# A change to a kernel

A Trainium2 kernel in raw Bass. Each change is traced through the code before it is run; then its result is given, and at the end why.

## The inputs

From the reference program:

~~~python
D_MODEL = 1024
BATCH = 1
SEQ = 512
DEPTH = 2
CHUNK = 64
N_MIXERS = 2
N_RWKV = (DEPTH + 1) // 2
N_MLSTM = DEPTH // 2
EPS = 1e-6
NEG = -1e30
RW_HEAD = 64
RW_HEADS = D_MODEL // RW_HEAD
LORA_W = 64
LORA_A = 64
LORA_G = 160
RW_SEGS = (D_MODEL, LORA_W, D_MODEL, D_MODEL, LORA_A, LORA_G)
RW_IN = sum(RW_SEGS)
GN_EPS = 64e-5
ML_HEADS = 8
ML_QK = D_MODEL // 2 // ML_HEADS
ML_V = D_MODEL // ML_HEADS
ML_QKW = 2 * ML_HEADS * ML_QK
ML_VW = ML_HEADS * ML_V
ML_IN = ML_QKW + 2 * ML_VW + 2 * ML_HEADS
CONV_W = 4
GATE_CAP = 15.0
D_FF = -(-(8 * D_MODEL) // (3 * 256)) * 256
N_RET_LAYERS = (DEPTH + 1) // 2
N_MLA_LAYERS = DEPTH // 2
ROPE_BASE = 10000.0
NORM_EPS = 1e-6
RET_HEADS = 4
RET_QK_DIM = D_MODEL // RET_HEADS
RET_V_DIM = 2 * RET_QK_DIM
RET_WIDTH = RET_HEADS * RET_V_DIM
RET_CHUNK = 128
MLA_HEADS = 16
MLA_NOPE = 128
MLA_ROPE = 64
MLA_V = 128
Q_LORA = 3 * D_MODEL // 4
KV_LORA = D_MODEL // 4
MLA_WIDTH = MLA_HEADS * MLA_V
Q_BLOCK = 128
PLE_DIM = 256
def setup_inputs(seed=0):
    out = dict(first_inputs(seed))
    for name, value in second_inputs(seed + 1).items():
        if name != "x":
            out[name + "_2"] = value
    return out
def setup_inputs(seed=0):
    import zlib
    import numpy as np
    out = dict(_drawn_inputs(seed))
    spreads = {}
    factors = {'rw_w2': 8.0,
     'rw_a0': 7.294,
     'rw_k_k': 6.302,
     'rw_k_a': 4.843,
     'rw_gn_w': 5.672,
     'rw_gn_b': 7.45,
     'ml_conv_b': 8.0,
     'ml_b_i': 23.401,
     'ml_hn_w': 4.421,
     'post_norm_g_2': 2.753,
     'ret_gn_g_2': 3.352,
     'mla_q_norm_g_2': 5.86,
     'mla_kv_norm_g_2': 3.603}
    for name, (base, spread) in spreads.items():
        noise = np.random.default_rng([zlib.crc32(name.encode()), seed]).standard_normal(out[name].shape)
        drawn = base * np.exp(spread * noise) if base else spread * noise
        out[name] = __import__('jax').numpy.asarray(drawn.astype(out[name].dtype))
    for name, factor in factors.items():
        out[name] = (out[name] * factor).astype(out[name].dtype)
    return out
~~~

## The kernel

This version passes the check below. Parts that the changes do not touch are left out, as marked.

~~~python
from contextlib import ExitStack
import numpy as np
import concourse.bass as bass
from concourse import mybir
F32 = mybir.dt.float32
F32R = mybir.dt.float32r
I32 = mybir.dt.int32
ALU = mybir.AluOpType
ACT = mybir.ActivationFunctionType
AX_X = mybir.AxisListType.X
P = 128
T = 512
D = 1024
KD = D // P
FF = 2816
# ... lines 16 to 41 left out
        self.sem, self.n = sem, 0
# ... lines 43 to 60 left out
class Chip:
    def __init__(self, nc, ctx, io):
# ... lines 63 to 77 left out
        self.ident = self.keep("ident", [P, P])
# ... lines 79 to 86 left out
        self.bank = [ctx.enter_context(nc.psum_tensor(f"bank{n}", [P, 512], F32)) for n in range(8)]
# ... lines 88 to 144 left out
    def keep_warm(self, pe, n, bank=7):
        for _ in range(n):
            pe.matmul(self.bank[bank][:, 0:P], self.ident[:, :], self.ones[:, :], start=True, stop=True)
# ... lines 148 to 157 left out
    def pe_features(self, pe, b0, u0, n, kt, rhs, before=None, split=None):
# ... lines 159 to 200 left out
    def pe_tokens(self, pe, b0, u0, n, kt, lhs, before=None, split=None, between=None):
# ... lines 202 to 236 left out
    def pe_long(self, pe, b0, u0, tiles, halves, kt, rhs, before=None, split=None):
# ... lines 238 to 273 left out
    def __init__(self, chip, b0, n, offset=None):
# ... lines 275 to 293 left out
    def wait(self, pe, b, i=0):
# ... lines 295 to 299 left out
    def __init__(self, chip, src, dst, tiles, gain, shift=None, bank=4, rstd=None, squares=None,
                 high=None, low=None, rooted=False, summed=False):
# ... lines 302 to 307 left out
        self.gain, self.shift, self.bank = gain, shift, chip.bank[bank]
# ... lines 309 to 364 left out
        sem = self.scaled[0] if self.shift or self.high else self.normed[0]
# ... lines 366 to 387 left out
class Step:
    def __init__(self, chip, name, results, tally=None):
        tally = tally or chip.step_tally()
        self.name, self.sem, self.base = name, tally.sem, tally.take(results)
    def of(self, k):
        return self.base + k + 1
# ... lines 394 to 396 left out
        self.sem = tally.sem
# ... lines 398 to 402 left out
        chip.entries[chip.phase] = self
class Tail:
# ... lines 405 to 414 left out
        chip.tail = self
# ... lines 416 to 436 left out
    def tensor(self, pe):
# ... lines 438 to 449 left out
        for j in range(T // P):
            mm = pe.matmul(c.bank[5][:, tok(j)], self.cols[:, j:j + 1].to_broadcast([P, P]), c.ident[:, :],
# ... lines 452 to 484 left out
        chip.entries[chip.phase] = self
# ... lines 486 to 491 left out
class RawTail:
# ... lines 493 to 499 left out
        chip.tail = self
    def next(self):
        return self.c.entries[self.phase + 1]
    def tile_scalar(self, act, n):
        nxt, S = self.next(), len(self.scales)
        self.ready(act, n)
        act.activation(nxt.high(n), self.c.x[:, n, :], ACT.Copy, scale=nxt.gain(n)).then_inc(nxt.rounded.sem, 1)
        for i, scale in enumerate(self.scales):
# ... lines 508 to 512 left out
        nxt, S = self.next(), len(self.scales)
# ... lines 514 to 524 left out
    def sums(self, pe, first):
        S = len(self.scales)
        for i in range(S):
            pe.wait_ge(self.added.sem, self.added.of(S * (KD - 3) + i))
            pe.matmul(self.c.bank[first + i][:, :], self.c.ones[:, :], self.acc[:, i, :], start=True, stop=False)
            pe.wait_ge(self.squared.sem, self.squared.of(S * (KD - 1) + i))
            pe.matmul(self.c.bank[first + i][:, :], self.c.ones[:, :], self.sq[:, i, (KD - 1) % 2, :],
# ... lines 532 to 547 left out
def ada_finish(chip, dve, first, last, biased, one_plus):
    dve.tensor_tensor(chip.mod[:, first:last], chip.mod[:, first:last], chip.v("ada_b")[:, first:last], ALU.add)\
       .then_inc(biased.sem, 1)
    dve.wait_ge(biased.sem, biased.of(0))
    for n in range(KD, 96, 24):
        if first <= n < last:
# ... lines 554 to 560 left out
class Rwkv:
    def __init__(self, chip):
# ... lines 563 to 571 left out
        chip.floor = chip.top
        self.grown, self.kept = PerPair(chip, "grown", 2, named=True), PerPair(chip, "kept", 1, named=True)
        self.keyed, self.s_mm = PerPair(chip, "keyed", 4, named=True), PerPair(chip, "s_mm", 4, named=True)
# ... lines 575 to 577 left out
        self.row_slots = [chip.over("ada_slot", [P, 2, D], F32, chip.ring_offset + 4 * SLOT * n) for n in (1, 3)]
# ... lines 579 to 581 left out
def sum_heads(chip, pe, out, n, products, cols=slice(0, T)):
# ... lines 583 to 585 left out
def spread_heads(chip, pe, out, n, rows):
    g, col = head_group(n), 32 * (n % 4) + 2 * (n // 4)
    for h in range(2):
        mm = pe.matmul(out[h * HEAD:(h + 1) * HEAD, :], chip.ident[g, col + h:col + h + 1].to_broadcast([32, HEAD]),
# ... lines 590 to 602 left out
def key(f, dve, p, keys, keys_free):
# ... lines 604 to 615 left out
def row_weights(chip, t):
    if t < 2 * KD:
        return chip.io["first"][6 + t // 2, :, t % 2 * D:(t % 2 + 1) * D]
# ... lines 619 to 632 left out
def rwkv_project(chip):
    chip.limit = SBUF
# ... lines 635 to 666 left out
    order = {s: n for n, s in enumerate("rkwavg")}
    rounds = {s: n for n, s in enumerate("rkv")}
# ... lines 669 to 681 left out
    part, mixed = Step(chip, "rw_part", 6 * KD), Step(chip, "rw_mixed", 6 * KD)
# ... lines 683 to 689 left out
    first, zeroed = Step(chip, "rw_first", 1), Step(chip, "rw_zeroed", 1)
# ... lines 691 to 697 left out
    def tensor(pe):
# ... lines 699 to 728 left out
        for j in range(T // P):
            mm = pe.matmul(chip.bank[4][:, tok(j)], rstd_cols[:, j:j + 1].to_broadcast([P, P]), chip.ident[:, :],
# ... lines 731 to 736 left out
        def first(k, n):
            return three(pe, chip.pair(u_r + n // 2)[n % 2][:, :], parts[n // 2], k, slice(n % 2 * P, (n % 2 + 1) * P),
                         moving("r")(k), k == 0, k == KD - 1)
        for k in range(KD - 2):
            ready("r")(k)
            for n in range(4):
# ... lines 743 to 745 left out
                first(k, n)
# ... lines 747 to 750 left out
        for n in range(4):
            for k in range(KD - 2, KD):
                if n == 0:
                    ready("r")(k)
                mm = first(k, n)
# ... lines 756 to 759 left out
        def head_sums(bank, products, step, half, done):
# ... lines 761 to 763 left out
            mm.then_inc(done.sem, 1)
# ... lines 765 to 775 left out
        for k in range(KD):
            for j, s in enumerate("wa"):
# ... lines 778 to 932 left out
    def vector(dve):
# ... lines 934 to 1023 left out
        dve.memset(f.e[:, :, 0:1], 1.0).then_inc(first.sem, 1)
# ... lines 1025 to 1043 left out
        dve.wait_ge(first.sem, first.of(0))
        dve.wait_ge(chain.sem, chain.of(3 * KD - 1))
        dve.wait_ge(bonus.sem, bonus.of(KD - 1))
        for n in range(2):
            key(f, dve, n, f.first_keys[n], lambda: chip.wait_tile(dve, b_v + 1 + n, 1))
# ... lines 1049 to 1054 left out
    def sync(sp, phase):
        x = chip.io["x"].rearrange("(k p) t -> p k t", p=P)
        sp.dma_start(chip.c_row[:, :], chip.io["c"].to_broadcast([P, D])).then_inc(c_in.sem, 16)
# ... lines 1058 to 1060 left out
        for n in range(2):
            sp.dma_start(w_first[:, n, :], chip.io["first"][n]).then_inc(w_in[n].sem, 16)
        for i in range(4):
            chip.load(sp, b_sh + i)
            sp.dma_start(scales[i // 2][:, i % 2, :], chip.io["first"][2 + i]).then_inc(scale_in[i].sem, 16)
# ... lines 1066 to 1079 left out
    def __init__(self, chip, name, per, pairs=KD, named=False):
        self.per = per
        self.step = Step(chip, "ch_" + name, per * pairs, chip.tally("ch_" + name) if named else None)
        self.sem = self.step.sem
    def wait(self, eng, p, k=None):
        eng.wait_ge(self.sem, self.step.of(p * self.per + (self.per - 1 if k is None else k)))
def rwkv_chunks(chip):
# ... lines 1087 to 1091 left out
    chip.top = chip.x_offset
# ... lines 1093 to 1095 left out
    chip.top = low_top
# ... lines 1097 to 1108 left out
    chip.top = f.e_offset + 4 * NC_ * (2 * CHUNK + 1)
# ... lines 1110 to 1119 left out
    chip.entries[chip.phase] = f
    cleared, bsum_copied = Step(chip, "ch_cleared", 1), Step(chip, "ch_bsum_copied", 1)
    grown, kept, keyed, s_mm = f.grown, f.kept, f.keyed, f.s_mm
# ... lines 1123 to 1147 left out
    ada_sum, f.last_merged = f.row_sums, y1_out
# ... lines 1149 to 1184 left out
    def tensor(pe):
        def scores(p, part):
            for n in range(4):
                c = 4 * part + n
                for h in range(2):
                    mm = pe.matmul(chip.bank[first_bank(p) + 2 * part + h][:, n * P:(n + 1) * P]
                                   .rearrange("p (a t) -> p a t", a=2), keys_of(p)[rows(h), c, :], f.all[rows(h), 0:5:4, p, chunk(c)], start=True, stop=True)
                    if n == 3:
                        mm.then_inc(s_mm.sem, 1)
# ... lines 1194 to 1201 left out
        def keys(p):
            for c in range(NC_):
                mm = pe.transpose(chip.bank[first_bank(p) + 2 + c // 4][:, (c % 4) * P:(c % 4 + 1) * P], keys_of(p)[:, c, :],
                                  chip.ident[:, :])
                if c % 4 == 3:
                    mm.then_inc(bk_mm.sem, 1)
        def turned_rows(p):
            for n in range(4):
                mm = pe.transpose(chip.bank[first_bank(p)][:, n * P:(n + 1) * P], f.nkk[:, p, n * P:(n + 1) * P],
                                  chip.ident[:, :])
# ... lines 1212 to 1324 left out
        for part in SCORES_AT[0]:
# ... lines 1326 to 1601 left out
    def vector(dve):
        def next_key(p):
            key(f, dve, p, keys_of(p), lambda: bk_mm.wait(dve, p - 1) if p > 2 else None)
# ... lines 1605 to 1613 left out
        def solve_blocks(p):
# ... lines 1615 to 1624 left out
            for j in range(1, 8):
# ... lines 1626 to 1628 left out
                dve.tensor_tensor(product8[:, :, 0:j, 0:j], y_blocks[:, :, 0:j, 0:j],
                                  low_blocks[:, :, 0:j, j].unsqueeze(2).to_broadcast([64, 2, j, j]), ALU.mult)\
# ... lines 1631 to 1634 left out
        def start_corner(p):
            y_all = square(sub[:, p % 2, 1, :])
            solved.wait(dve, p, 13)
            dve.tensor_tensor(product, low_all[:, 0:8, 8:16].unsqueeze(2).to_broadcast([64, 8, 8, 8]),
                              y_all[:, 8:16, 8:16].rearrange("p k j -> p j k").unsqueeze(1)
                              .to_broadcast([64, 8, 8, 8]), ALU.mult).then_inc(solved.sem, 1)
            solved.wait(dve, p, 14)
            dve.tensor_reduce(half[:, :, :], product, AX_X, ALU.add).then_inc(solved.sem, 1)
        def finish_corner(p):
            y_all = square(sub[:, p % 2, 1, :])
            solved.wait(dve, p, 15)
            dve.tensor_tensor(product, y_all[:, 0:8, 0:8].unsqueeze(2).to_broadcast([64, 8, 8, 8]),
                              half[:, :, :].rearrange("p k j -> p j k").unsqueeze(1).to_broadcast([64, 8, 8, 8]),
# ... lines 1648 to 1656 left out
        def mask(n):
# ... lines 1658 to 1662 left out
            for m, part in enumerate(SCORES_AT.get(n, (0, 1))):
                for h in range(2):
                    s_mm.wait(dve, n, 2 * m + h)
                    dve.tensor_tensor(SC[n % 3][:, h, 4 * part:4 * part + 4, CHUNK:3 * CHUNK],
                                      bank(first_bank(n) + 2 * part + h, P),
                                      chip.k("causal").unsqueeze(1).to_broadcast([P, 4, P]), ALU.mult)\
# ... lines 1669 to 1740 left out
        def decay_of(g, c):
            return ends[:, half_pairs * g:half_pairs * (g + 1), c:c + 1].to_broadcast([P, half_pairs, CHUNK])
        def part(buf, g):
            return buf[:, half_pairs * g:half_pairs * (g + 1), :]
# ... lines 1745 to 1789 left out
        ada_sum.wait(dve, 2 * KD - 1)
        ada_finish(chip, dve, 3 * KD, 5 * KD, ada_biased, ada_one_plus)
        collect_late(NC_ - 1)
    def gpsimd(pool):
        zeros_out.wait(pool, 0)
        for p in range(KD):
# ... lines 1796 to 1804 left out
            for par in range(2):
                pool.tensor_tensor(Lm[p % 2][rows(par), :, :], scores_of(p, par)[:, :, 2 * CHUNK:3 * CHUNK],
                                   chip.k("levels")[rows(par), 0:CHUNK].unsqueeze(1)
                                   .to_broadcast([64, NS, CHUNK]), ALU.mult).then_inc(level.sem, 1)
# ... lines 1809 to 1830 left out
    def sync(sp, phase):
# ... lines 1832 to 1846 left out
        def send_inverse(p, which=(0, 1)):
# ... lines 1848 to 1883 left out
        for p in range(3, KD):
# ... lines 1885 to 1895 left out
            if p == KD - 3:
                ada_sum.wait(sp, ROWS_IN_FIRST_SLOT - 1)
# ... lines 1898 to 1907 left out
def rwkv_output(chip):
    chip.limit = SBUF - 8 * SLOT
    f = chip.rwkv
    rows = chip.keep("gn_rows", [P, T])
# ... lines 1912 to 1972 left out
    def scalar(act):
# ... lines 1974 to 1977 left out
        for n, cols in enumerate(halves):
# ... lines 1979 to 1996 left out
    def vector(dve):
        def gate(n):
            dve.tensor_tensor(z[:, n, :], f.r[:, n, :], f.cum[:, n, :], ALU.mult).then_inc(with_gate.sem, 1)
        for n, cols in enumerate(halves):
            dve.wait_ge(root.sem, root.of(n))
            dve.reciprocal(rows[:, cols], rows[:, cols]).then_inc(inverse.sem, 1)
            if n == 0:
                gate(0)
# ... lines 2005 to 2008 left out
        for n in range(KD):
# ... lines 2010 to 2015 left out
            if n + 1 < KD:
                gate(n + 1)
# ... lines 2018 to 2022 left out
        def gains(half, first, last):
            for n in range(first, last):
# ... lines 2025 to 2039 left out
    chip.floor = chip.base_floor
    return tensor, scalar, vector, gpsimd, sync
def residual(chip, dve, b0, u0, gain, tail, second_half=None):
# ... lines 2043 to 2054 left out
class Seven:
    A11, S1, S2, A12, S3, S4, A22 = range(7)
    QUARTER = KD // 2
    def __init__(self, chip, blocks, behind, lower, s1, s2, s4, extra, moving, banks):
# ... lines 2059 to 2061 left out
        self.done, self.seeded = Step(chip, "seven_done", 5 * n), Step(chip, "seven_seeded", 3 * n)
# ... lines 2063 to 2082 left out
    def wait_done(self, eng, d, i):
# ... lines 2084 to 2087 left out
        else:
            n = {self.A11: 0, self.S1: 1, self.S2: 2, self.S3: 3, self.S4: 4}[i]
            eng.wait_ge(self.done.sem, self.done.of(5 * d + n))
# ... lines 2091 to 2157 left out
    def product(self, pe, d, i, name, fresh):
        pe.wait_ge(self.rest.sem, self.rest.of(7 * d + i))
        w_high, w_low, bank = self.high_place(d, i), self.place(d, i, 1), self.bank(d, name)
# ... lines 2161 to 2171 left out
        mm.then_inc(self.done.sem, 1)
# ... lines 2173 to 2253 left out
def ffn(chip, layer):
# ... lines 2255 to 2266 left out
    for part in FF_UNITS:
# ... lines 2268 to 2276 left out
    ada_slot = chip.keep("ada_slot", [P, 2, D])
    extra = chip.keep("extra_high", [P, 3, KD // 2, 2 * P], F32R)
    first = Split(chip, b0, 2)
    Entry(chip, first, b0, norm)
# ... lines 2281 to 2287 left out
    for p, d in enumerate(firsts):
# ... lines 2289 to 2300 left out
    rows = [(chip.io["gains"][layer, 1, n // 4][:, n % 4, :], m + 40 + n) for n in range(KD)]
# ... lines 2302 to 2306 left out
    ada_sum = Step(chip, "ada_sum", len(rows))
# ... lines 2308 to 2320 left out
    def hidden_place(t, d, half):
        p = [p for p, part in enumerate(FF_UNITS) if d in part][0]
# ... lines 2323 to 2326 left out
    def tensor(pe):
        def parts(k):
            return h_high[:, k, :], h_low[:, k, :]
        chip.pe_first(pe, b0, u0, KD, parts, lambda k: norm.wait_high(pe, k), lambda k: norm.wait(pe, k), first)
        chip.pe_features(pe, b0 + 1, u0 + 1, 1, KD, parts, split=first)
        seven.set_bits(pe, h_high[:, 0, :])
        for p, part in enumerate(FF_UNITS):
# ... lines 2334 to 2354 left out
    def scalar(act):
# ... lines 2356 to 2361 left out
        def gate(d, half):
# ... lines 2363 to 2385 left out
        for p, part in enumerate(FF_UNITS):
            b, u = downs[p]
            for d in part:
# ... lines 2389 to 2411 left out
                gate(d, 0)
# ... lines 2413 to 2418 left out
                gate(d, 1)
# ... lines 2420 to 2445 left out
    def vector(dve):
        rows_done = [0]
        def take_rows(count):
            for t in range(rows_done[0], rows_done[0] + count):
                dve.wait_ge(here[t % 2].sem, here_base[t % 2] + 16 * (t // 2 + 1))
                ada_tile(chip, dve, ada_slot[:, t % 2, :], rows[t][1]).then_inc(ada_sum.sem, 1)
# ... lines 2452 to 2510 left out
        for p, part in enumerate(FF_UNITS):
# ... lines 2512 to 2549 left out
            if p == 0:
                dve.wait_ge(ada_sum.sem, ada_sum.of(KD - 1))
                ada_finish(chip, dve, m + 40, m + 48, gain_biased, gain_none)
                dve.wait_ge(gain_biased.sem, gain_biased.of(0))
            if p + 1 == len(FF_UNITS):
                if ada_next:
                    dve.wait_ge(ada_sum.sem, ada_sum.of(len(rows) - 1))
# ... lines 2557 to 2588 left out
    def sync(sp, phase):
        sent = [0]
        def send_rows(count):
            for t in range(sent[0], sent[0] + count):
                if t >= 2:
                    sp.wait_ge(ada_sum.sem, ada_sum.of(t - 2))
                sp.dma_start(ada_slot[:, t % 2, :], rows[t][0]).then_inc(here[t % 2].sem, 16)
# ... lines 2596 to 2615 left out
def mlstm(chip):
    m = 48
    H = ML_HEADS
    ST = T // P
    W = ML_V + 1
    h, h_high, h_low = chip.keep_pair("h", [P, KD, T])
    qk_offset = chip.top
    qk = chip.keep("qk", [P, KD, T])
    v_offset = chip.top
    v = chip.keep("v_tok", [P, ST, H, W])
    og_offset = chip.top
    og = chip.keep("o_gate", [P, KD, T])
    z_low = chip.over("z_low", [P, KD, T], F32R, og_offset)
    m_offset = chip.top
    m_all = chip.keep("m_all", [P, H, T])
    z_high = chip.over("z_high", [P, KD, T], F32R, m_offset)
    wts = chip.over("weights", [P, 2, 10 * P], F32, chip.top)
    pad = chip.keep("conv_in", [P, 2, T + CONV_W - 1])
    conv = chip.keep("conv_out", [P, 2, T])
    ones_row = chip.keep("ones_row", [40, T])
    dg = chip.keep("m_diagonal", [P, 2, T])
    nd = chip.keep("num_den", [P, ST, W])
    squares = chip.keep("num_squares", [P, ST, P])
# ... lines 2639 to 2645 stand in the diff
    ada_slot = chip.keep("ada_slot", [P, 2, D])
    rows = range(ADA_EARLY, 40)
    here = [chip.tally(f"ada_here{s}") for s in range(2)]
    here_base = [t.take(16 * len(rows) // 2) for t in here]
    ada_sum = Step(chip, "ada_sum", len(rows))
    biased, one_plus = Step(chip, "ada_biased", 1), Step(chip, "ada_one_plus", 1)
    norm = Norm(chip, lambda k: chip.x[:, k, :], lambda k: h[:, k, :], KD,
                lambda k: chip.mod[:, m + 8 + k:m + 9 + k], lambda k: chip.mod[:, m + k:m + k + 1],
                high=lambda k: h_high[:, k, :], low=lambda k: h_low[:, k, :], rstd=chip.tail.rstd, rooted=True)
    b_qk, u_qk = chip.take_blocks(4), chip.take_groups(4)
    b_g, u_g = chip.take_blocks(1), chip.take_groups(1)
    b_v, u_v = chip.take_blocks(4), chip.take_groups(4)
    b_o, u_o = chip.take_blocks(4), chip.take_groups(4)
    b_w, u_w = chip.take_blocks(4), chip.take_groups(4)
    split = Split(chip, b_qk, 17)
# ... lines 2661 to 2671 stand in the diff
    scaled, t_mm = Step(chip, "ml_scaled", ST * H), Step(chip, "ml_t_mm", H)
    half, og_ready = Step(chip, "ml_half", 2), Step(chip, "ml_og", H)
    z_mul, z_rounded, z_ready = Step(chip, "ml_z_product", H), Step(chip, "ml_z_rounded", H), Step(chip, "ml_z", H)
    OFF = {0: 4 * P, 2: 7 * P, 1: 8 * P}
    ROWS_BEHIND = {3: (0, 1), 4: (2,), 5: (3,), 6: (4,), 7: (5, 6), 8: (7, 8), 10: range(9, 15), 11: range(15, 18)}
    def part(hd):
        return slice(64 * (hd % 2), 64 * (hd % 2) + 64)
    def weight(hd, i, j):
        at_ = i * P if i == j else OFF[i] + (j - i - 1) * P
        return wts[:, hd % 2, at_:at_ + P]
    def turned_bank(hd):
        if hd == H - 1:
            return chip.bank[4]
        return chip.pair(u_o + (hd + 1) // 2 + 1)[(hd + 1) % 2]
    def last_bank(hd):
        return chip.pair(u_o + hd // 2 + 1)[1 - hd % 2]
    def tensor(pe):
        def parts(k):
            return h_high[:, k, :], h_low[:, k, :]
# ... lines 2691 to 2697 stand in the diff
            mm.then_inc(cols_mm.sem, 1)
            for n in range(ST):
                mm = pe.matmul(chip.bank[6][:, n * H:(n + 1) * H], mt[:, n * P:(n + 1) * P], chip.ident[0:H, 0:H],
                               start=True, stop=True)
            mm.then_inc(cols_mm.sem, 1)
# ... lines 2703 to 2726 stand in the diff
                pe.wait_ge(nd_copy.sem, nd_copy.of(2 * (hd - 1)))
            chip.wait_pair(pe, u_o + hd // 2 + 1)
            if hd >= 2:
                pe.wait_ge(z_mul.sem, z_mul.of(hd - 2))
            for j in range(ST):
                out = last_bank(hd)[:, 0:W] if j == ST - 1 else chip.bank[7][:, j * W:(j + 1) * W]
                for i in range(j + 1):
                    mm = pe.matmul(out, weight(hd, i, j), v[:, i, hd, :], start=(i == 0), stop=(i == j))
                if j >= ST - 2:
                    mm.then_inc(nd_mm.sem, 1)
        def turn(hd):
            pe.wait_ge(scaled.sem, scaled.of(ST * hd + ST - 1))
            if hd < H - 1:
                chip.wait_pair(pe, u_o + (hd + 1) // 2 + 1)
            for j in range(ST):
                mm = pe.transpose(turned_bank(hd)[:, j * P:(j + 1) * P], nd[:, j, 0:P], chip.ident[:, :])
            mm.then_inc(t_mm.sem, 1)
        def out_gate(hd):
            b, u = b_o + hd // 2, u_o + hd // 2
            if hd % 2 == 0:
                split.wait(pe, b)
                chip.wait_pair(pe, u)
# ... lines 2749 to 2756 left out
        def out_tile(n, first, last):
            b = b_w + n // 2
            for k in range(first, last):
# ... lines 2760 to 2781 left out
        pe.wait_ge(bc_ready.sem, bc_ready.of(H - 1))
        pe.wait_ge(enm_ready.sem, enm_ready.of(0))
        pe.wait_ge(cols_ready.sem, cols_ready.of(0))
        pe.wait_ge(qk_ready.sem, qk_ready.of(KD - 1))
        pe.wait_ge(padded.sem, padded.of(2))
        scores(0)
        for hd in range(H):
# ... lines 2789 to 2812 left out
    def scalar(act):
        def silu(n):
            act.wait_ge(taps.sem, taps.of(4 * n + 3))
            act.activation(qk[:, n, :], conv[:, n % 2, :], ACT.Silu, bias=chip.v("conv_b")[:, n:n + 1])\
               .then_inc(qk_ready.sem, 1)
# ... lines 2818 to 2831 left out
        act.activation(gb[:, :], chip.v("gate_b")[0:40, :], ACT.Copy, scale=1.0 / GATE_CAP).then_inc(gate.sem, 1)
        act.wait_ge(gate.sem, gate.of(0))
        chip.wait_tile(act, b_g, 1)
        act.activation(lf, chip.pair(u_g)[0][32:32 + H, :], ACT.Tanh, bias=gb[32:32 + H, 1:2],
                       scale=1.0 / GATE_CAP).then_inc(gate.sem, 1)
        act.activation(li, chip.pair(u_g)[0][0:H, :], ACT.Tanh, bias=gb[0:H, 0:1],
                       scale=1.0 / GATE_CAP).then_inc(gate.sem, 1)
        act.wait_ge(gate.sem, gate.of(2))
        act.sem_inc(chip.pair_free[u_g % 2], 2)
        split.high(act, b_g + 2)
        act.activation(lf, lf, ACT.Exp, scale=-GATE_CAP).then_inc(gate.sem, 1)
        act.wait_ge(gate.sem, gate.of(3))
        act.activation(lf, lf, ACT.Ln, bias=chip.ones[32:32 + H, 0:1]).then_inc(gate.sem, 1)
        for s in range(4):
            for j in range(2):
                chip.wait_tile(act, b_v + s, j)
                act.activation(v[:, 2 * j:2 * j + 2, 2 * s:2 * s + 2, 0:ML_V],
                               chip.pair(u_v + s)[j][:, :].rearrange("p (a b n) -> p a b n", a=2, b=2), ACT.Copy)\
                   .then_inc(chip.pair_free[(u_v + s) % 2], 1)
            split.high(act, b_v + s + 2)
            if s == 2:
                act.wait_ge(cols_mm.sem, cols_mm.of(1))
                act.activation(enm[:, :, :], chip.bank[6][:, 0:ST * H].rearrange("p (a n) -> p a n", a=ST), ACT.Exp,
                               scale=-1.0).then_inc(enm_ready.sem, 1)
        def exponentials(hd):
            act.wait_ge(dgm.sem, dgm.of(hd))
            act.wait_ge(bc_ready.sem, bc_ready.of(hd))
            if hd == 0:
                act.wait_ge(cols_ready.sem, cols_ready.of(0))
                act.wait_ge(qk_ready.sem, qk_ready.of(KD - 1))
            if hd >= 2:
                act.wait_ge(nd_mm.sem, nd_mm.of(2 * (hd - 2) + 1))
            for i in range(ST):
                act.activation(weight(hd, i, i), dg[:, hd % 2, i * P:(i + 1) * P], ACT.Exp,
                               bias=ecol[:, i, hd:hd + 1], scale=-1.0).then_inc(ex.sem, 1)
# ... lines 2867 to 2872 stand in the diff
            act.wait_ge(nd_mm.sem, nd_mm.of(2 * hd + 1))
            act.activation(nd[:, 0:ST - 1, :], chip.bank[7][:, 0:(ST - 1) * W].rearrange("p (a n) -> p a n", a=ST - 1),
                           ACT.Copy).then_inc(nd_copy.sem, 1)
            act.activation(nd[:, ST - 1, :], last_bank(hd)[:, 0:W], ACT.Copy).then_inc(nd_copy.sem, 1)
        def scale(hd):
            act.wait_ge(factor.sem, factor.of(hd))
            for j in range(ST):
                act.activation(nd[:, j, 0:P], nd[:, j, 0:P], ACT.Copy, scale=cols[:, 5, j, :]).then_inc(scaled.sem, 1)
# ... lines 2881 to 2886 stand in the diff
                copy_sums(hd - 1)
            if hd >= 2:
                round_z(hd - 2)
            if hd + 1 < H:
# ... lines 2891 to 2896 stand in the diff
               .then_inc(chip.pair_free[u % 2], 1)
            if hd % 2:
                split.high(act, b_o + hd // 2 + 2)
        copy_sums(H - 1)
        round_z(H - 2)
        scale(H - 1)
        round_z(H - 1)
        split.high(act, b_w + 2)
        tail.square(act, 0)
        tail.square(act, 1)
        split.high(act, b_w + 3)
        tail.square(act, 2)
        tail.square(act, 3)
        tail.next().split.high(act, tail.next().b0)
        for n in range(4, KD - 1):
            tail.square(act, n)
        tail.scalar(act)
    def vector(dve):
        rows_done = [0]
        def take_rows(count):
            for t in range(rows_done[0], rows_done[0] + count):
                dve.wait_ge(here[t % 2].sem, here_base[t % 2] + 16 * (t // 2 + 1))
                ada_tile(chip, dve, ada_slot[:, t % 2, :], 48 + rows[t]).then_inc(ada_sum.sem, 1)
# ... lines 2920 to 2923 left out
        for n in range(KD):
            u = u_qk + n // 2
            dve.wait_ge(chip.pair_free[u % 2], 2 * (u // 2) + n % 2 + 1)
            if n >= 2:
                dve.wait_ge(qk_ready.sem, qk_ready.of(n - 2))
            for j in range(CONV_W):
                w = chip.v("conv_w")[:, j * KD + n:j * KD + n + 1]
                src, dst = pad[:, n % 2, j:j + T], conv[:, n % 2, :]
                if j == 0:
                    dve.tensor_scalar(dst, src, w, None, ALU.mult).then_inc(taps.sem, 1)
                else:
                    dve.wait_ge(taps.sem, taps.of(4 * n + j - 1))
                    dve.scalar_tensor_tensor(out=dst, in0=src, scalar=w, in1=dst, op0=ALU.mult, op1=ALU.add)\
                       .then_inc(taps.sem, 1)
            if n % 2:
                take_rows(1)
        take_rows(3)
        dve.wait_ge(gate.sem, gate.of(4))
        dve.wait_ge(padded.sem, padded.of(1))
        dve.tensor_tensor_scan(lfc, ones_row[32:32 + H, :], lf, 0.0, ALU.mult, ALU.subtract).then_inc(gate_v.sem, 1)
        dve.wait_ge(gate_v.sem, gate_v.of(0))
        dve.tensor_copy(bsum, lfc).then_inc(gate_v.sem, 1)
        dve.wait_ge(gate_v.sem, gate_v.of(1))
        dve.scalar_tensor_tensor(out=ee, in0=li, scalar=GATE_CAP, in1=bsum, op0=ALU.mult, op1=ALU.subtract)\
           .then_inc(gate_v.sem, 1)
# ... lines 2949 to 2960 stand in the diff
        take_rows(3)
        def weigh(hd):
# ... lines 2963 to 2969 stand in the diff
        def normalise(hd):
            d = nd[:, :, ML_V:W]
            dve.wait_ge(nd_copy.sem, nd_copy.of(2 * hd + 1))
            if hd:
                dve.wait_ge(scaled.sem, scaled.of(ST * hd - 1))
            dve.scalar_tensor_tensor(out=dn, in0=d, scalar=-1.0, in1=enm[:, :, hd:hd + 1], op0=ALU.mult, op1=ALU.max)\
               .then_inc(den.sem, 1)
            for j in range(ST):
                dve.scalar_tensor_tensor(out=squares[:, j, :], in0=nd[:, j, 0:P], scalar=1.0 / ML_V,
                                         in1=nd[:, j, 0:P], op0=ALU.mult, op1=ALU.mult,
                                         accum_out=ms[:, j, :]).then_inc(sq.sem, 1)
                if j == 0:
                    dve.wait_ge(den.sem, den.of(5 * hd))
                    dve.tensor_tensor(dn, dn, d, ALU.max).then_inc(den.sem, 1)
                if j == 1:
                    dve.wait_ge(den.sem, den.of(5 * hd + 1))
                    dve.reciprocal(rd, dn).then_inc(den.sem, 1)
            dve.wait_ge(den.sem, den.of(5 * hd + 2))
            dve.wait_ge(sq.sem, sq.of(ST * hd + ST - 1))
            dve.tensor_tensor(q, ms, rd, ALU.mult).then_inc(den.sem, 1)
            dve.wait_ge(den.sem, den.of(5 * hd + 3))
            dve.tensor_tensor(q, q, rd, ALU.mult).then_inc(den.sem, 1)
            dve.wait_ge(power.sem, power.of(2 * hd + 1))
# ... lines 2993 to 2998 left out
        for hd in range(H):
# ... lines 3000 to 3007 left out
        dve.wait_ge(ada_sum.sem, ada_sum.of(len(rows) - 1))
# ... lines 3009 to 3011 left out
    def gpsimd(pool):
        def mask(hd):
            pool.wait_ge(bc_ready.sem, bc_ready.of(hd))
# ... lines 3015 to 3049 left out
        for hd in range(H):
# ... lines 3051 to 3068 left out
    def sync(sp, phase):
        for n in range(17):
# ... lines 3071 to 3073 left out
            for t in ROWS_BEHIND.get(n, ()):
                if t >= 2:
                    sp.wait_ge(ada_sum.sem, ada_sum.of(t - 2))
                sp.dma_start(ada_slot[:, t % 2, :], chip.io["ada_next"][rows[t]]).then_inc(here[t % 2].sem, 16)
# ... lines 3078 to 3082 left out
class Rope:
    def __init__(self, chip, column, tables_first=False):
        self.chip, self.column = chip, column
# ... lines 3086 to 3095 left out
    def load(self, act):
        act.dma_start(self.pos[:, :], self.chip.io["pos"].to_broadcast([P, T])).then_inc(self.pos_ready.sem, 16)
# ... lines 3098 to 3107 left out
    def reduce(self, dve):
# ... lines 3109 to 3118 left out
        for q, part in enumerate((TWO_PI_1, TWO_PI_2, TWO_PI_3)):
# ... lines 3120 to 3132 left out
        chip.post, self.chip, self.phase = self, chip, chip.phase
    def next(self):
        return self.chip.entries[self.phase + 1]
def retention(chip):
    ST, RH = T // P, RET_HEADS
# ... lines 3138 to 3162 left out
    before = chip.tail
# ... lines 3164 to 3178 left out
    s_mm, wt = Step(chip, "ret_scores", RH * ST), Step(chip, "ret_weight", RH * ST)
# ... lines 3180 to 3191 left out
    def tensor(pe):
# ... lines 3193 to 3205 left out
        def scores(hd):
# ... lines 3207 to 3209 left out
            for i in range(ST):
# ... lines 3211 to 3215 left out
                mm.then_inc(s_mm.sem, 1)
# ... lines 3217 to 3231 left out
        def spread_rstd(hd):
            pe.wait_ge(recip.sem, recip.of(hd))
            for t in range(ST):
                mm = pe.matmul(chip.bank[1][:, tok(t)], rstd_col[:, t:t + 1].to_broadcast([P, P]), chip.ident[:, :],
# ... lines 3236 to 3241 left out
        for i in range(ST):
            mm = pe.matmul(chip.bank[6][:, i:i + 1], rho[:, tok(i)], chip.ident[:, 0:1],
# ... lines 3244 to 3247 left out
        for hd, (b, u) in enumerate(heads):
# ... lines 3249 to 3259 left out
        def out_tile(r, tile, first, last):
# ... lines 3261 to 3263 left out
            for n in range(first, last):
# ... lines 3265 to 3287 left out
    def scalar(act):
# ... lines 3289 to 3318 left out
        def round_weights(hd):
            for i in range(ST):
                act.wait_ge(wt.sem, wt.of(hd * ST + i))
# ... lines 3322 to 3335 left out
        def round_z(first, last):
            for n in range(first, last):
                act.wait_ge(z_ready.sem, z_ready.of(n))
                act.activation(z_high[:, n, :], z[:, n, :], ACT.Copy).then_inc(z_rounded.sem, 1)
        for hd, (b, u) in enumerate(heads):
# ... lines 3341 to 3367 left out
    def vector(dve):
# ... lines 3369 to 3401 left out
        def rope_of(hd, m):
# ... lines 3403 to 3410 left out
            for r, (a, f) in enumerate(((x1, rope.cos), (x2, rope.sin), (x2, rope.cos), (x1, rope.sin))):
# ... lines 3412 to 3414 left out
            for a, op in enumerate((ALU.subtract, ALU.add)):
# ... lines 3416 to 3435 left out
        def weights(hd):
            for i in range(ST):
                n = hd * ST + i
                dve.wait_ge(s_mm.sem, s_mm.of(n))
                if hd and i == 0:
                    dve.wait_ge(o_mm.sem, o_mm.of(hd * VT - 1))
                dve.scalar_tensor_tensor(out=weight[:, later(i)], in0=chip.bank[4 + i][:, i * P:T],
                                         scalar=float(RET_QK) ** -0.5, in1=fall[:, hd, 0:T - i * P],
                                         op0=ALU.mult, op1=ALU.mult).then_inc(wt.sem, 1)
# ... lines 3445 to 3457 left out
        def finish(hd, each=None):
# ... lines 3459 to 3468 left out
        def rest_of_z(first, last):
            for n in range(first, last):
# ... lines 3471 to 3474 left out
        for hd in range(RH):
# ... lines 3476 to 3512 left out
        chip.entries[chip.phase] = self
        split.prefetched = split.swapped = True
    def tensor(self, pe):
        chip = self.c
# ... lines 3517 to 3536 left out
        chip, a = self.c, self.a
# ... lines 3538 to 3607 left out
def ple(chip, layer):
# ... lines 3609 to 3612 left out
    chip.top = chip.base_floor + 4 * 6 * KD * T
# ... lines 3614 to 3618 left out
    gate = Step(chip, "ple_gate", KD)
# ... lines 3620 to 3623 left out
        tail, chip.out_ready = None, added
# ... lines 3625 to 3629 left out
    def scalar(act):
        for n in range(KD):
# ... lines 3632 to 3635 left out
            act.activation(sig[:, n % 2, :], chip.pair(u)[n % 2][:, :], ACT.Sigmoid).then_inc(gate.sem, 1)
            act.wait_ge(gate.sem, gate.of(n))
# ... lines 3638 to 3651 left out
    def vector(dve):
        for n in range(KD):
            dve.wait_ge(gate.sem, gate.of(n))
# ... lines 3655 to 3661 left out
def mla(chip):
    ST, H = T // P, MLA_HEADS
# ... lines 3664 to 3689 left out
    chip.top = chip.base_floor + 7 * 4 * KD * T
# ... lines 3691 to 3697 left out
    kn_high, kn_low = (chip.over("k_nope_" + n, [P, 4, T], F32R, k_offset + 16 * T * i)
                       for i, n in enumerate(("high", "low")))
    assert k_offset + 32 * T <= chip.limit
    before = chip.tail
# ... lines 3702 to 3724 left out
    s_mm = Step(chip, "mla_scores", H * ST)
# ... lines 3726 to 3739 left out
    def turned_place(hd, i):
        bank, first = {0: (0, 0), 1: (1, P), 2: (2 + (hd + 1) % 2, 0), 3: (1, 0)}[i]
        return chip.bank[bank][:, first:first + WIDE[i]]
    def row(j, first=0, last=None):
        at_ = P * (j * (j + 1) // 2)
        return slice(at_ + first * P, at_ + (j + 1 if last is None else last) * P)
    def tensor(pe):
# ... lines 3747 to 3756 left out
        chip.pe_features(pe, b_g, u_g, 4, KD, h_parts, split=split)
# ... lines 3758 to 3762 left out
        for qt in range(4):
# ... lines 3764 to 3788 left out
            def scores(hd):
                a = hd % 4
                for j in range(ST):
# ... lines 3792 to 3798 left out
                    pe.matmul(out, qr[:, a, tok(j)], kr_low[:, keys], start=False, stop=True).then_inc(s_mm.sem, 1)
            def values(hd):
                for i in TURNS:
# ... lines 3802 to 3804 left out
                    for j in range(i, ST):
                        if i == 0:
                            pe.wait_ge(soft.sem, soft.of(hd * ST + j))
                        mm = pe.transpose(out[:, tok(j - i)], pr[:, row(j, i, i + 1)], chip.ident[:, :])
# ... lines 3809 to 3844 left out
    def scalar(act):
# ... lines 3846 to 3859 left out
        def gate(n):
# ... lines 3861 to 3864 left out
        for n in range(8):
            gate(n)
        q_norm.root_and_round(act, each=lambda k: gate(8 + k))
        kv_norm.root_and_round(act)
        gate(14)
        gate(15)
# ... lines 3871 to 3934 left out
    def vector(dve):
# ... lines 3936 to 3938 left out
        for n in range(QT + CT):
# ... lines 3940 to 3948 left out
            if n == 4:
                for j, f in enumerate((rope.cos, rope.sin)):
# ... lines 3951 to 3954 left out
        def turn_pair(n, out, x1, x2, cos=rope.cos[:, :], sin=rope.sin[:, :]):
            for m, (a, b) in enumerate(((x1, cos), (x2, sin), (x2, cos), (x1, sin))):
# ... lines 3957 to 3969 left out
        def gate(n):
# ... lines 3971 to 3975 left out
        def rest_of_z(first, last):
            for n in range(first, last):
# ... lines 3978 to 3980 left out
        for n in range(8):
            gate(n)
# ... lines 3983 to 3986 left out
        q_norm.vector(dve, each=lambda k: gate(8 + k))
        kv_norm.vector(dve)
        gate(14)
        gate(15)
        for qt in range(4):
# ... lines 3992 to 4003 left out
            for half, op in enumerate((ALU.subtract, ALU.add)):
# ... lines 4005 to 4036 left out
            def maxima(hd):
                for j in range(ST):
# ... lines 4039 to 4042 left out
                    dve.wait_ge(s_mm.sem, s_mm.of(n))
# ... lines 4044 to 4088 left out
def block_trunk(nc, io, phases):
    with ExitStack() as ctx:
        chip = Chip(nc, ctx, io)
# ... lines 4092 to 4094 left out
        for phase in phases:
            chip.begin_phase()
            first = chip.blocks
            program = phase(chip)
            programs.append(program[:4])
            syncs.append((range(first, chip.blocks), program[4] if len(program) > 4 else None))
# ... lines 4101 to 4109 left out
        def _(sp):
            for n, (blocks, sync) in enumerate(syncs):
# ... lines 4112 to 4122 left out
        def _(pe):
            for n, (tensor, _, _, _) in enumerate(programs):
# ... lines 4125 to 4129 left out
        def _(act):
            for n, (_, scalar, _, _) in enumerate(programs):
# ... lines 4132 to 4135 left out
        def _(dve):
# ... lines 4137 to 4142 left out
            for n, (_, _, vector, _) in enumerate(programs):
# ... lines 4144 to 4147 left out
        def _(pool):
            pool.memset(chip.ident[:, :], 0.0).then_inc(const_ready, 1)
            pool.wait_ge(const_ready, CONSTS - 1)
            pool.affine_select(out=chip.ident[:, :], in_=chip.ident[:, :], compare_op=ALU.not_equal, fill=1.0,
                               base=0, pattern=[[-1, P]], channel_multiplier=1).then_inc(const_ready, 1)
            for n, (_, _, _, gpsimd) in enumerate(programs):
# ... lines 4154 to 4188 left out
def stream_ffn(i, layer):
    w, w_down = i["ffn_w_gu"][layer], i["ffn_w_down"][layer]
    both = weight_blocks(w[:, :2 * P], KD, P), weight_blocks(w[:, FF:FF + 2 * P], KD, P)
    out = [np.stack([np.stack([side[t, :, :KD * P].reshape(P, KD, P) for side in both], 2).reshape(P, SLOT)
                     for t in range(2)])]
    gate, up = (weight_blocks(w[:, n * FF:(n + 1) * FF], KD, 2 * P) for n in range(2))
    row = 0
    for part, n in zip(FF_UNITS, FF_PARTS):
        for d in part:
            out += [gate[d + 1:d + 2], up[d + 1:d + 2]]
# ... lines 4199 to 4238 left out
def vectors(i):
    conv = tiles(i["ml_conv_w"][0])
    gate = np.zeros((P, 2), np.float32)
    gate[:ML_HEADS, 0], gate[32:32 + ML_HEADS, 1] = i["ml_b_i"][0], i["ml_b_f"][0]
    parts = {
        "ada_b": tiles(i["ada_b"]), "mix": tiles(i["rw_mix"]), "w0": tiles(i["rw_w0"]),
        "a0": tiles(i["rw_a0"]), "k_k": tiles(i["rw_k_k"]), "k_a": tiles(i["rw_k_a"]), "r_k": tiles(i["rw_r_k"]),
        "gn_w": tiles(i["rw_gn_w"]), "gn_b": tiles(i["rw_gn_b"]), "conv_w": conv, "conv_b": tiles(i["ml_conv_b"]),
        "hn_w": tiles(i["ml_hn_w"]), "gate_b": gate, "final_w": tiles(i["final_w"]), "c": tiles(i["c"]),
# ... lines 4248 to 4277 left out
def ada_blocks(i, first, last):
    return [ada_tiles(i, 0).reshape(24, 2, P, D).transpose(0, 2, 1, 3).reshape(24, P, 2 * D)[first:last]]
# ... lines 4280 to 4290 left out
def kernel(**inputs):
# ... lines 4292 to 4294 left out
    arrays = {
# ... lines 4296 to 4298 left out
        "first": first_blocks(i),
# ... lines 4300 to 4314 left out
~~~

## The check

Each version is built for the chip and then run in the instruction-level simulator with its race detector on. The run must end, and the outputs must be finite and agree with the reference within bounds. A version can fail by a data race, a semaphore race, a deadlock, NaN or inf, wrong values, a read of memory that it has not written, or a refusal by the build. The simulator fills memory that was never written with NaN and refuses most reads of bytes that still belong to an earlier tile.

## Change 1, to the kernel above

~~~diff
--- before.py
+++ after.py
@@ -2639,7 +2639,7 @@
     cols = chip.keep("token_cols", [P, 7, ST, 1])
     rows = chip.keep("gate_rows", [40, 5, T])
     li, bsum, ee, mm_, mt = (rows[0:H, n, :] for n in range(5))
-    lf, lfc = rows[32:32 + H, 0, :], rows[32:32 + H, 1, :]
+    lf, lfc, mm_far = (rows[32:32 + H, n, :] for n in (0, 1, 3))
     gb = chip.keep("gate_bias", [40, 2])
     ecol, enm = chip.keep("e_col", [P, ST, H]), chip.keep("exp_neg_m", [P, ST, H])
     hn = chip.keep("half_hn", [P, KD])
@@ -2661,11 +2661,12 @@
     Entry(chip, split, b_qk, norm)
     tail = Tail(chip, v_offset, u_w)
     padded, taps, qk_ready = Step(chip, "ml_padded", 3), Step(chip, "ml_taps", 4 * KD), Step(chip, "ml_qk", KD)
-    gate, gate_v = Step(chip, "ml_gate", 5), Step(chip, "ml_gate_v", 5)
+    gate, gate_v = Step(chip, "ml_gate", 5), Step(chip, "ml_gate_v", 6)
     cols_mm, cols_ready, enm_ready = Step(chip, "ml_cols_mm", 2), Step(chip, "ml_cols", 1), Step(chip, "ml_enm", 1)
-    bc_mm, bc_ready = Step(chip, "ml_bc_mm", H), Step(chip, "ml_bc", H)
+    bc_mm, bc_ready = [Step(chip, f"ml_bc_mm{n}", H // 2) for n in range(2)], Step(chip, "ml_bc", H)
     dgm, ex = Step(chip, "ml_masked", H), Step(chip, "ml_exp", 7 * H)
-    s_mm, wt = Step(chip, "ml_s_mm", 3 * H), Step(chip, "ml_weight", 3 * H)
+    s_mm = [Step(chip, f"ml_s_mm{n}", k * H) for n, k in enumerate((1, 2, 1))]
+    wt, doubled = Step(chip, "ml_weight", 3 * H), Step(chip, "ml_doubled", 2 * H)
     nd_mm, nd_copy = Step(chip, "ml_nd_mm", 2 * H), Step(chip, "ml_nd_copy", 2 * H)
     sq, den, power, factor = Step(chip, "ml_sq", ST * H), Step(chip, "ml_den", 5 * H), Step(chip, "ml_pow", 2 * H), \
         Step(chip, "ml_factor", H)
@@ -2691,7 +2692,7 @@
         def z_parts(k):
             return z_high[:, k, :], z_low[:, k, :]
         def gate_columns():
-            pe.wait_ge(gate_v.sem, gate_v.of(4))
+            pe.wait_ge(gate_v.sem, gate_v.of(5))
             for n in range(ST):
                 mm = pe.matmul(chip.bank[7][:, n * H:(n + 1) * H], ee[:, n * P:(n + 1) * P], chip.ident[0:H, 0:H],
                                start=True, stop=True)
@@ -2703,24 +2704,26 @@
         def broadcast(hd):
             if hd >= 2:
                 pe.wait_ge(bc_ready.sem, bc_ready.of(hd - 2))
-            pe.matmul(chip.bank[4 + hd % 2][:, :], chip.ident[0:H, hd:hd + 1].to_broadcast([H, P]), mm_,
-                      start=True, stop=True).then_inc(bc_mm.sem, 1)
+            first = 32 * (hd % 2)
+            g = slice(first, first + H)
+            pe.matmul(chip.bank[4 + hd % 2][:, :], chip.ident[g, first + hd:first + hd + 1].to_broadcast([H, P]),
+                      mm_far if hd % 2 else mm_, start=True, stop=True).then_inc(bc_mm[hd % 2].sem, 1)
         def scores(hd):
-            key, query = qk[part(hd), 4 + hd // 2, :], qk[part(hd), hd // 2, :]
-            def score(out, i, t0):
+            home, away = part(hd), part(hd + 1)
+            near = qk[home, 4 + hd // 2, :], qk[home, hd // 2, :]
+            far = conv[away, 1, :], conv[away, 0, :]
+            def score(out, i, t0, side):
+                key, query = side
                 return pe.matmul(out, key[:, i * P:(i + 1) * P], query[:, t0:t0 + out.shape[1]], start=True, stop=True)
             if hd:
-                pe.wait_ge(wt.sem, wt.of(3 * (hd - 1)))
+                pe.wait_ge(wt.sem, wt.of(3 * (hd - 1) + 2))
+            pe.wait_ge(doubled.sem, doubled.of(2 * hd + 1))
+            score(chip.bank[5][:, 0:3 * P], 0, P, near).then_inc(s_mm[1].sem, 1)
             for i in range(ST):
-                mm = score(chip.bank[4][:, i * P:(i + 1) * P], i, i * P)
-            mm.then_inc(s_mm.sem, 1)
-            if hd:
-                pe.wait_ge(wt.sem, wt.of(3 * (hd - 1) + 1))
-            score(chip.bank[5][:, 0:3 * P], 0, P)
-            score(chip.bank[5][:, 3 * P:T], 2, 3 * P).then_inc(s_mm.sem, 1)
-            if hd:
-                pe.wait_ge(wt.sem, wt.of(3 * (hd - 1) + 2))
-            score(chip.bank[6][:, 0:2 * P], 1, 2 * P).then_inc(s_mm.sem, 1)
+                mm = score(chip.bank[4][:, i * P:(i + 1) * P], i, i * P, far)
+            mm.then_inc(s_mm[0].sem, 1)
+            score(chip.bank[6][:, 0:2 * P], 1, 2 * P, near).then_inc(s_mm[2].sem, 1)
+            score(chip.bank[5][:, 3 * P:T], 2, 3 * P, far).then_inc(s_mm[1].sem, 1)
         def sums(hd):
             pe.wait_ge(wt.sem, wt.of(3 * hd + 2))
             if hd:
@@ -2867,6 +2870,15 @@
             for i in (0, 2, 1):
                 act.activation(wts[:, hd % 2, OFF[i]:OFF[i] + (ST - 1 - i) * P], m_all[:, hd, (i + 1) * P:T], ACT.Exp,
                                bias=ecol[:, i, hd:hd + 1], scale=-1.0).then_inc(ex.sem, 1)
+        def double(hd):
+            if hd == 0:
+                act.wait_ge(qk_ready.sem, qk_ready.of(KD - 1))
+            if hd >= 2:
+                act.wait_ge(s_mm[0].sem, s_mm[0].of(hd - 2))
+                act.wait_ge(s_mm[1].sem, s_mm[1].of(2 * (hd - 2) + 1))
+            for n in range(2):
+                act.activation(conv[part(hd + 1), n, :], qk[part(hd), 4 * n + hd // 2, :], ACT.Copy)\
+                   .then_inc(doubled.sem, 1)
         def copy_sums(hd):
             if hd:
                 act.wait_ge(t_mm.sem, t_mm.of(hd - 1))
@@ -2881,6 +2893,8 @@
         def round_z(hd):
             act.wait_ge(z_mul.sem, z_mul.of(hd))
             act.activation(z_high[:, hd, :], og[:, hd, :], ACT.Copy).then_inc(z_rounded.sem, 1)
+        double(0)
+        double(1)
         exponentials(0)
         for hd in range(H):
             if hd:
@@ -2891,6 +2905,8 @@
                 exponentials(hd + 1)
             if hd:
                 scale(hd - 1)
+            if hd + 2 < H:
+                double(hd + 2)
             chip.wait_tile(act, b_o + hd // 2, hd % 2)
             u = u_o + hd // 2
             act.activation(og[:, hd, :], chip.pair(u)[hd % 2][:, :], ACT.Tanh, scale=0.5)\
@@ -2949,12 +2965,13 @@
         dve.wait_ge(gate_v.sem, gate_v.of(2))
         dve.tensor_tensor_scan(mm_, ee, ee, 0.0, ALU.max, ALU.max).then_inc(gate_v.sem, 1)
         dve.wait_ge(gate_v.sem, gate_v.of(3))
+        dve.tensor_copy(mm_far, mm_).then_inc(gate_v.sem, 1)
         dve.tensor_tensor(mt, bsum, mm_, ALU.add).then_inc(gate_v.sem, 1)
         dve.wait_ge(cols_mm.sem, cols_mm.of(0))
         dve.tensor_copy(ecol[:, :, :], chip.bank[7][:, 0:ST * H].rearrange("p (a n) -> p a n", a=ST))\
            .then_inc(cols_ready.sem, 1)
         for hd in range(H):
-            dve.wait_ge(bc_mm.sem, bc_mm.of(hd))
+            dve.wait_ge(bc_mm[hd % 2].sem, bc_mm[hd % 2].of(hd // 2))
             dve.tensor_copy(m_all[:, hd, :], chip.bank[4 + hd % 2][:, :]).then_inc(bc_ready.sem, 1)
             if hd % 2:
                 take_rows(2)
@@ -2963,7 +2980,7 @@
             w = wts[:, hd % 2, :]
             for n, (a, b, bank, done) in enumerate(((0, 4 * P, 4, 3), (4 * P, 8 * P, 5, 5), (8 * P, 10 * P, 6, 6))):
                 dve.wait_ge(ex.sem, ex.of(7 * hd + done))
-                dve.wait_ge(s_mm.sem, s_mm.of(3 * hd + n))
+                dve.wait_ge(s_mm[n].sem, s_mm[n].of(2 * hd + 1 if n == 1 else hd))
                 dve.scalar_tensor_tensor(out=w[:, a:b], in0=chip.bank[bank][:, 0:b - a], scalar=float(ML_QK) ** -0.5,
                                          in1=w[:, a:b], op0=ALU.mult, op1=ALU.mult).then_inc(wt.sem, 1)
         ms, dn, rd, q, root, fac = (cols[:, n, :, :] for n in range(6))
~~~

### Trace

1. Inventory, in diff order.
 - `mm_far` names `rows[32:40, 3, :]`.
 - `gate_v` grows to 6 results. `bc_mm` becomes two steps of 4, and `s_mm` becomes three steps of 8, 16 and 8. `doubled` is new, with 16 results.
 - `gate_columns` waits `gate_v.of(5)`.
 - `broadcast` sends odd heads through partitions 32:40.
 - `scores` reads `near` from `qk` and `far` from `conv`. It is reordered over banks 5, 4, 6, 5 and waits on `wt` and `doubled`.
 - ScalarE gets `double(hd)`, which writes `conv`. It is called for heads 0 and 1 before `exponentials(0)`, then for hd+2 inside the loop.
 - VectorE adds the copy into `mm_far`, and its waits on `bc_mm` and `s_mm` are reindexed.

2. Does the `gate_v` count match? The increments are: scan of `lfc` 0, `bsum` 1, `ee` 2, `mm_` 3, `mm_far` 4, `mt` 5. That makes six against a declared 6. The copy stands after `dve.wait_ge(gate_v.sem, gate_v.of(3))`, so it reads a finished `mm_`. PE's `of(5)` covers both the copy and `mt`, since VectorE is FIFO. The position of `gate_columns` ahead of `broadcast` is in lines left out. The old broadcast had no wait of its own for `mm_` either, and the copy is now covered by the same final count.

3. Is `mm_far` a free and legal place? `rows` is [40, 5, T]. On partitions 32:40, index 0 is `lf` and index 1 is `lfc`, so index 3 is unused. The copy has one input, and moving between quadrants matches `dve.tensor_copy(bsum, lfc)`. In `broadcast(1)` the stationary operand is `ident[32:40, 33:34]`, whose single 1 sits on row 33, which holds head 1 of `ident` relative to `first`. It picks row 33 of `mm_far`, the copy of `mm_` row 1. For head 7 the column is 39 and the row is 39. Correct.

4. Are the split `bc_mm` waits right? Head 0 waits `bc_mm[0].of(0)`, head 1 waits `bc_mm[1].of(0)`, head 6 waits `bc_mm[0].of(3)` and head 7 waits `bc_mm[1].of(3)`. Each step has four results. Banks 4 and 5 alternate, and reuse waits `bc_ready.of(hd - 2)`. Closed.

5. Do the `s_mm` counts work? Per head, `s_mm[0]` gets 1, `s_mm[1]` gets 2 and `s_mm[2]` gets 1. VectorE waits `hd`, `2*hd+1` and `hd`. Head 1's first increment of `s_mm[1]` comes after `wt.of(2)`, which needs both of head 0's bank 5 increments. No early increment can meet the wait.

6. Can the two writes of bank 5 collide? The near score writes columns 0:384 from one row half, and the far score writes 384:512 from the other. The Trainium skill (PSUM page) says two TensorE writes from different row tiles of one tiling mode into one bank and quadrant raise a collision. In between stand the far bank 4 group, 4 × 128 = 512 columns, and the near bank 6 score. The far bank 5 score queues behind 512 columns on its own rows, against 384 for the near one. No semaphore orders them. This stays a possible fault resting on stream lengths.

7. Does `double` copy the right data? For head 0, n=0 puts `qk[0:64, 0, :]` (query) in `conv[64:128, 0, :]`, and n=1 puts `qk[0:64, 4, :]` (key) in `conv[64:128, 1, :]`. `far` is `conv[away, 1, :], conv[away, 0, :]`, key then query. Head 7 copies `qk[64:128, 3]` and `qk[64:128, 7]` to `conv[0:64]`. The indices are right. Before `double(0)`, `qk_ready.of(KD - 1)` means every silu has finished reading `conv`, and each silu follows its taps. Head 2's copy waits for head 0's far matmuls via `s_mm[0].of(0)` and `s_mm[1].of(1)`. Against `conv` under its own name, that closes.

8. Who else owns the bytes of `conv`? The layout lines are `wts = chip.over("weights", [P, 2, 10 * P], F32, chip.top)`, then `pad = chip.keep("conv_in", [P, 2, T + CONV_W - 1])` and `conv = chip.keep("conv_out", [P, 2, T])`. `over` takes an explicit offset, as in `z_low` at `og_offset` and `z_high` at `m_offset`, laid over kept buffers. With T0 = `chip.top`, in bytes per partition:
 - `wts`: T0 to T0+10240, head parity 0 in 0:5120 and parity 1 in 5120:10240.
 - `pad`: 2 × 515 × 4 = 4120, so 0:4120.
 - `conv`: 4128:8224, with slot 0 in 4128:6176 and slot 1 in 6176:8224.
 - `ones_row`: 8224:10272.
 The body of `over` is left out. That it does not move `top` is supported by `exponentials(0)` waiting for `qk_ready.of(KD - 1)`, which orders the weights after the last use of `pad` and `conv`. The weights were meant to replace a dead `conv`.

9. What happens now that `conv` lives on? ScalarE issues `double(0)`, `double(1)`, `exponentials(0)`. The last writes `weight(0, i, i)` in bytes 0:2048 and the off-diagonal blocks in bytes 2048:5120, on all 128 partitions. Bytes 4128:5120 are `conv[:, 0, 0:248]`, the doubled queries of heads 0 and 1. `exponentials(1)` then writes 5120:10240, covering the rest of slot 0 and all of slot 1, the keys.

10. Is PE's read of `conv` in `scores(0)` ordered against those writes? Before it, PE waits for `bc_ready`, `enm_ready`, `cols_ready`, `qk_ready`, `padded` and `doubled.of(1)`. None comes after `exponentials(0)`. In the other direction, `exponentials(0)` waits `dgm.of(0)`, `bc_ready.of(0)`, `cols_ready` and `qk_ready`. None is a completion of `scores(0)`. `exponentials(1)` has no `nd_mm` wait either, since `hd >= 2` fails. So the far matmuls' reads of `conv[64:128, 0, :]` and ScalarE's writes to `wts[:, 0, 1032:1280]` have no order between them.

11. Does a later head escape? `double(2)` writes `conv[64:128]`, which shares bytes with `wts` of head 1 while `sums(1)` still may read them. Its only waits are on head 0's score counters. Head 2's copies and head 1's weights overwrite each other again. The overlap recurs.

12. Ranking. The overlap of the doubled keys and queries with the weights tile is met at head 0 on every schedule, as unordered access between ScalarE and PE. Wrong scores would follow from the same bytes, but the detector should report the race first. The bank 5 pairing of step 6 is a lesser suspicion of the same class. The forecast is a data race. The remaining doubt is the unprinted body of `over`.

Verdict before the run: it fails with a data race (chance of passing: 9 in 100).

### Result

The version failed with a data race.

~~~text
RaceCondition: Single-core race (core 0)
WRITE(weights_103_151) without proper synchronization with prior op WRITE(conv_out_105_153) which is Activation instruction #632, but this WRITE is only synchronized with Activation instructions through #624.
Prior Instruction I-17396 : ACT Activation wait:S[step12]>=159 out=[dt.float32@conv_out_105_153_set+65536:[[1024, 64], [1, 512]]] in=[dt.float32@qk_97_145_set:[[4096, 64], [1, 512]], 0, 1, 0] func=ActivationFunctionType.Copy  update:S[step27]++1
Current Instruction I-17410 : ACT Activation out=[dt.float32@weights_103_151_set+1024:[[2560, 128], [1, 256]]] in=[dt.float32@m_all_101_149_set+256:[[4096, 128], [1, 256]], dt.float32@e_col_113_161_set+8:[[32, 128], [1, 1]], -1, 0] func=ActivationFunctionType.Exp  update:S[step22]++1
~~~

## Trying a fix

Steps 8 and 9 found it. Prior I-17396 is `double(0)` with n=0: +65536 is 64 rows of 1024 elements. Current I-17410 is `exponentials(0)` with i=1: weight elements 1024:1280 meet `conv` from element 1032. The doubles need bytes outside `wts`; dead `gate_rows` has them.

~~~diff
--- before.py
+++ after.py
@@ -2638,5 +2638,7 @@
     squares = chip.keep("num_squares", [P, ST, P])
     cols = chip.keep("token_cols", [P, 7, ST, 1])
+    far_offset = chip.top
     rows = chip.keep("gate_rows", [40, 5, T])
+    far_qk = chip.over("far_qk", [P, 2, T], F32, far_offset)
     li, bsum, ee, mm_, mt = (rows[0:H, n, :] for n in range(5))
     lf, lfc, mm_far = (rows[32:32 + H, n, :] for n in (0, 1, 3))
@@ -2712,5 +2714,5 @@
             home, away = part(hd), part(hd + 1)
             near = qk[home, 4 + hd // 2, :], qk[home, hd // 2, :]
-            far = conv[away, 1, :], conv[away, 0, :]
+            far = far_qk[away, 1, :], far_qk[away, 0, :]
             def score(out, i, t0, side):
                 key, query = side
@@ -2873,4 +2875,5 @@
         def double(hd):
             if hd == 0:
+                act.wait_ge(bc_ready.sem, bc_ready.of(H - 1))
                 act.wait_ge(qk_ready.sem, qk_ready.of(KD - 1))
             if hd >= 2:
@@ -2878,5 +2881,5 @@
                 act.wait_ge(s_mm[1].sem, s_mm[1].of(2 * (hd - 2) + 1))
             for n in range(2):
-                act.activation(conv[part(hd + 1), n, :], qk[part(hd), 4 * n + hd // 2, :], ACT.Copy)\
+                act.activation(far_qk[part(hd + 1), n, :], qk[part(hd), 4 * n + hd // 2, :], ACT.Copy)\
                    .then_inc(doubled.sem, 1)
         def copy_sums(hd):
~~~

The copies take 4096 of the 10240 bytes of `gate_rows`, apart from `wts`, with no space added. The wait for `bc_ready.of(H - 1)` puts them after every broadcast, and ScalarE already waited for `cols_mm.of(1)`. Printed lines show no cycle through that wait, since PE needs it before `scores(0)` too. Left-out lines could still use the rows later, and the bank 5 pairing of step 6 may now show. Chance of passing: 77 in 100.

The patched version failed with a data race.

~~~text
PsumBankConflict: PSUM bank conflict (core 0): PE WRITE(bank5) and the earlier PE WRITE(bank5) both use PSUM bank 5, partitions 0-31, and nothing orders them: the earlier instruction is PE instruction #5745 and engine PE is only synchronized with PE instructions through #5744. PSUM collision: two Tensor Engine matmuls from different row tiles (stationary operands at SBUF partitions 0 and 64, tiling mode 64x128) write the same PSUM bank quadrant (partitions 0-127 and 0-127) without ordering. The PE array runs different row tiles of one tiling mode concurrently; on trn2 this is NRT error 1004 (PSUM_COLLISION) at 4 or more fp32 columns per matmul and silently wrong sums at 1-2 columns. Order the two with a semaphore wait, or put them on different banks. (neuron-cc's scheduler fences such pairs, in a pass concourse does not run; Tile serializes the accesses to each PSUM bank.)
[cut]
~~~

### A second try, on top of the first

The run shows the first fault gone and another that it hid: the weights race no longer appears, and the suspicion of step 6 does. The message, cut at its end, names two PE writes of bank 5 from row tiles at partitions 0 and 64. PE is synchronized through #5744 and the earlier write is #5745, likely the first score of `scores(0)`. There `near` starts at partition 0 and `far` at 64: near fills columns 0:384 of bank 5, far fills 384:512, with only bank 4 and bank 6 scores between. Queue order does not order different row tiles of one tiling mode. The change set this off by making the second bank 5 score `far`. A wait must stand between the two. The near score already increments `s_mm[1]` as result `2 * hd`. Banks 4 and 6 each keep one side per head, and `wt` orders successive heads.

~~~diff
--- before.py
+++ after.py
@@ -2726,4 +2726,5 @@
             mm.then_inc(s_mm[0].sem, 1)
             score(chip.bank[6][:, 0:2 * P], 1, 2 * P, near).then_inc(s_mm[2].sem, 1)
+            pe.wait_ge(s_mm[1].sem, s_mm[1].of(2 * hd))
             score(chip.bank[5][:, 3 * P:T], 2, 3 * P, far).then_inc(s_mm[1].sem, 1)
         def sums(hd):
~~~

The near score's completion now precedes the far score in bank 5 for every head. Its increment is the first of that head's two, issued before the wait, so no deadlock arises, and the second increment follows the wait. VectorE and `double` still wait for `2 * hd + 1`. No count changes. What remains is a fault in left-out lines, a use of `gate_rows` there, or another hidden conflict. Chance of passing: 84 in 100.

The patched version passed the check.

The pass confirms the two tries together: neither the space in `gate_rows` nor the bank 5 wait was proven alone, and the patched version was not run on a chip. It cures both faults. It gives up the overlap of the near and far scores in bank 5. The first try's `bc_ready.of(H - 1)` wait is more than the printed lines need. `double(0)` writes only partitions 64:128, outside `gate_rows`. The later copies to partitions 0:64 cover indices 0 and 1 of the rows, while the broadcasts read index 3. The printed readers of indices 0 and 1 are finished by `cols_mm.of(1)`, which ScalarE had already waited for. A version without that wait was not run. That no left-out line uses the dead rows was a guess.

## Why change 1 failed

Two rules decide the case. Off TensorE, the check wants a wait or an explicit drain between two overlapping writes even when one engine issues both. ScalarE waited for nothing from `doubled`. In the passing kernel `conv` was dead before the weights came, closed by `qk_ready.of(KD - 1)`.

The second rule is on the Trainium skill's PSUM page: TensorE writes from different row tiles must not be in one bank and quadrant at the same time. Within one tiling mode queue order does not keep them apart. Before the change all scores of a head read one row half, and `wt` waits for each bank kept successive heads, which use opposite halves, apart.

A chip would be harmed by the first fault (not run): `exponentials(1)` precedes `double(2)` on ScalarE, and `double(2)` writes bytes 4128:8224 on partitions 64:128, over part of head 1's weights. It waits only for head 0's scores, while head 1's weights still have to be weighed and summed.

The trace in hindsight. The forecast was right. Steps 8 and 9 decided it.

Step 12 is false in "as unordered access between ScalarE and PE" as the first fault met: the reported pair is two ScalarE writes. Its "doubled keys and queries" is too wide for that pair: `exponentials(0)` reaches only slot 0, the queries, and the keys in slot 1 are first overlapped by `exponentials(1)`, as step 9 says.

Step 8's inference about the unprinted `over` is settled by the first message. Step 6's bank 5 doubt was a real second fault: the first try's run reported it once the overlap was gone. The patched version keeps that pairing and puts a wait for `s_mm[1].of(2 * hd)` between its two scores.

To carry over. When a change reuses an old scratch buffer later in the phase, lay out in bytes every `over` tile that starts near it, and check the first write on each side for a wait, between two instructions of the same engine too. Where a change moves matmuls to another row half, look for a wait between two row tiles that write one bank and quadrant.
